# A change to a kernel

A Trainium2 kernel in raw Bass. Each change is traced through the code before it is run; then its result is given, and at the end why.

## The inputs

From the reference program:

~~~python
D_MODEL = 2048
BATCH = 1
SEQ = 512
DEPTH = 1
DEC_BATCH = 8
DEC_SEQ = 8
PAST_LEN = 4096
PAGE_SIZE = 128
D_SSM = D_MODEL // 2
SSM_GROUP_CH = 16
SSM_GROUPS = D_SSM // SSM_GROUP_CH
SSM_STATE = 64
DT_MIN = 1e-3
DT_MAX = 1e-1
D_CONV = D_MODEL // 2
CONV_WIDTH = 3
N_IN = 2 * D_SSM + 4 * D_CONV + 2 * D_MODEL
SPLIT_POINTS = (D_SSM, 2 * D_SSM, 2 * D_SSM + D_CONV, 2 * D_SSM + 2 * D_CONV,
                2 * D_SSM + 3 * D_CONV, 2 * D_SSM + 4 * D_CONV,
                2 * D_SSM + 4 * D_CONV + D_MODEL)
DN_ALPHA = (2 * DEPTH) ** 0.25
DN_BETA = (8 * DEPTH) ** -0.25
LN_EPS = 1e-5
kernel_name = 's5_shortconv_gated_hybrid_step'
_drawn_inputs = setup_inputs
def setup_inputs(seed: int = 0) -> dict:
    key = jax.random.key(seed)
    ks = jax.random.split(key, 24)
    f32 = jnp.float32
    nrm = lambda k, shape, s: jax.random.normal(k, shape, f32) * s
    G, P, GC = SSM_GROUPS, SSM_STATE, SSM_GROUP_CH
    x_prompt = nrm(ks[0], (BATCH, SEQ, D_MODEL), 1.0)
    x_sample = nrm(ks[1], (DEC_BATCH, DEC_SEQ, D_MODEL), 1.0)
    state_ssm_re = nrm(ks[2], (DEPTH, DEC_BATCH, G, P), 0.3)
    state_ssm_im = nrm(ks[3], (DEPTH, DEC_BATCH, G, P), 0.3)
    state_conv = nrm(ks[4], (DEPTH, DEC_BATCH, CONV_WIDTH - 1, D_CONV), 1.0)
    w_in = nrm(ks[5], (DEPTH, D_MODEL, N_IN), D_MODEL ** -0.5)
    ssm_a_re = -0.5 + nrm(ks[6], (DEPTH, G, P), 0.01)
    n_idx = jnp.arange(P, dtype=f32) * math.pi
    ssm_a_im = n_idx + nrm(ks[7], (DEPTH, G, P), 0.01)
    ssm_log_dt = jax.random.uniform(ks[8], (DEPTH, G), f32,
                                    math.log(DT_MIN), math.log(DT_MAX))
    ssm_b_re = nrm(ks[9], (DEPTH, G, P, GC), (2 * GC) ** -0.5)
    ssm_b_im = nrm(ks[10], (DEPTH, G, P, GC), (2 * GC) ** -0.5)
    ssm_c_re = nrm(ks[11], (DEPTH, G, GC, P), P ** -0.5)
    ssm_c_im = nrm(ks[12], (DEPTH, G, GC, P), P ** -0.5)
    ssm_d = nrm(ks[13], (DEPTH, D_SSM), 1.0)
    w_glu = nrm(ks[14], (DEPTH, D_SSM, D_SSM), D_SSM ** -0.5)
    w_out_a = nrm(ks[15], (DEPTH, D_SSM, D_MODEL), DN_BETA * D_SSM ** -0.5)
    conv_w = nrm(ks[16], (DEPTH, CONV_WIDTH, D_CONV), CONV_WIDTH ** -0.5)
    w_out_c = nrm(ks[17], (DEPTH, D_CONV, D_MODEL), DN_BETA * D_CONV ** -0.5)
    w_o = nrm(ks[18], (DEPTH, D_MODEL, D_MODEL), DN_BETA * D_MODEL ** -0.5)
    ln_g = 1.0 + nrm(ks[19], (DEPTH, D_MODEL), 0.01)
    ln_b = nrm(ks[20], (DEPTH, D_MODEL), 0.01)
    return {'x_prompt': x_prompt, 'x_sample': x_sample,
            'state_ssm_re': state_ssm_re, 'state_ssm_im': state_ssm_im,
            'state_conv': state_conv, 'w_in': w_in,
            'ssm_a_re': ssm_a_re, 'ssm_a_im': ssm_a_im, 'ssm_log_dt': ssm_log_dt,
            'ssm_b_re': ssm_b_re, 'ssm_b_im': ssm_b_im,
            'ssm_c_re': ssm_c_re, 'ssm_c_im': ssm_c_im, 'ssm_d': ssm_d,
            'w_glu': w_glu, 'w_out_a': w_out_a, 'conv_w': conv_w,
            'w_out_c': w_out_c, 'w_o': w_o, 'ln_g': ln_g, 'ln_b': ln_b}
def setup_inputs(seed=0):
    import zlib
    import numpy as np
    out = dict(_drawn_inputs(seed))
    spreads = {}
    factors = {'ssm_a_re': 4.312,
     'ssm_c_re': 5.743,
     'ssm_c_im': 5.844,
     'w_glu': 4.853,
     'ln_g': 5.808,
     'ln_b': 5.738}
    for name, (base, spread) in spreads.items():
        noise = np.random.default_rng([zlib.crc32(name.encode()), seed]).standard_normal(out[name].shape)
        drawn = base * np.exp(spread * noise) if base else spread * noise
        out[name] = __import__('jax').numpy.asarray(drawn.astype(out[name].dtype))
    for name, factor in factors.items():
        out[name] = (out[name] * factor).astype(out[name].dtype)
    return out
~~~

## The kernel

This version passes the check below. Parts that the changes do not touch are left out, as marked.

~~~python
import numpy as np
import concourse.bass as bass
import concourse.mybir as mybir
from concourse.alu_op_type import AluOpType as ALU
F32 = mybir.dt.float32
F32R = mybir.dt.float32r
I32 = mybir.dt.int32
ACT = mybir.ActivationFunctionType
P = 128
D_MODEL = 2048
D_SSM = 1024
D_CONV = 1024
# ... lines 13 to 15 left out
TOK = SEQ + DEC_B * DEC_T
TH = TOK // 2
KH = 8
KX = D_MODEL // P
NB = 8
GC = 16
STATE = 64
GROUPS = 64
ALPHA = float(2.0 ** 0.25)
LN_EPS = 1e-5
GELU_C = 0.044715
GELU_S = 2.0 * float(np.sqrt(2.0 / np.pi))
T = 8
# ... lines 29 to 34 stand in the diff
BLK = GROUPS // NG
COLS = NG * CH
ENDS = 1 + DEC_B
# ... lines 38 to 40 left out
SETUP = GROUPS + STATE
KROW = (T - 1) * GC + T * GC
H_U = 0
# ... lines 44 to 58 stand in the diff
LN2_LO = -2.12194440e-4
TWO_PI = 2.0 * np.pi
PI_A = 6.28125
PI_B = float(np.float32(np.round((TWO_PI - PI_A) * 2.0 ** 20) / 2.0 ** 20))
PI_C = float(TWO_PI - PI_A - PI_B)
PI_LESS = 3.1415925
# ... lines 65 to 70 stand in the diff
    def mark(self, ins):
        ins.then_inc(self.sem, 1)
        self.k += 1
    def value(self):
        return self.k
def build(nc, d):
    sb = lambda name, shape, dt=F32: nc.alloc_sbuf_tensor(name, shape, dt)
    sem = nc.alloc_semaphore
    w_raw = sb("w_raw", [P, NW, KH * P])
    w_hi = [sb(f"w_hi{i}", [P, KH * P], F32R) for i in range(NW)]
    w_lo = [sb(f"w_lo{i}", [P, KH * P], F32R) for i in range(NW)]
# ... lines 82 to 89 left out
    base = nc.sbuf_base + (-nc.sbuf_base) % 32
    end = nc.sbuf_usable_end
    class Region:
        def __init__(self, at):
            self.at = at
        def __call__(self, name, shape, dt=F32):
            t = nc.alloc_sbuf_tensor_at(name, shape, dt, offset=self.at)
            self.at += -(-4 * int(np.prod(shape[1:])) // 32) * 32
            assert self.at <= end, (name, self.at, end)
            return t
# ... lines 100 to 112 left out
    x0 = r.at
    xh = r("xh", [P, KX, TOK], F32R)
    xl = r("xl", [P, KX, TOK], F32R)
    s0 = r.at
# ... lines 117 to 141 left out
    c0 = r.at
# ... lines 143 to 146 left out
    setup_top = r.at
    out_st = [r(f"out_st{i}", [P, TOK]) for i in range(4)]
# ... lines 149 to 151 left out
    r = Region(s0)
    x_raw = r("x_raw", [P, KX, TOK])
    r = Region(max(s1, r.at))
# ... lines 155 to 159 left out
    pw = r("pw", [P, 9, 2, SETUP])
    tt = [r(f"tt{i}", [P, 8 * GROUPS]) for i in range(2)]
# ... lines 162 to 179 stand in the diff
    gc_in = [r(f"gc_in{i}", [P, TOK]) for i in range(2)]
# ... lines 181 to 191 stand in the diff
    acc_d = r("acc_d", [P, TOK])
    acc_q = r("acc_q", [P, TOK])
    sq = [r(f"sq{i}", [P, TOK]) for i in range(2)]
    assert r.at <= r2 + 4 * 8 * TOK
    o_st = r("o_st", [P, 8, TH])
    r = Region(r2 + 4 * KX * TOK)
# ... lines 198 to 200 left out
    acc = nc.alloc_psum_tensor("acc", [P, 2, 2, 512], F32)
    s_ps = nc.alloc_psum_tensor("s_ps", [P, 3, 512], F32)
    k_ps = nc.alloc_psum_tensor("k_ps", [P, 512], F32)
    def d_ps(t):
        return s_ps[:, t, 0:TH]
    def q_ps(t):
        return k_ps[:, 0:TH] if t else s_ps[:, 2, 0:TH]
    def halves_of(ps):
        return ps[:, :, 0:TH]
    def two(ap):
        return ap.rearrange("p (t n) -> p t n", t=2)
    def of_half(x, t):
        return x[:, t * TH:(t + 1) * TH]
# ... lines 214 to 227 left out
    y_dram = nc.dram_tensor("y_dram", [NB, P, TOK], F32, kind="Internal").ap()
    yc_dram = nc.dram_tensor("yc_dram", [NB, P, TOK], F32, kind="Internal").ap()
    sz_dram = nc.dram_tensor("sz_dram", [NB, P, TOK], F32, kind="Internal").ap()
    sg_dram = nc.dram_tensor("sg_dram", [2 * KX, P, TOK], F32, kind="Internal").ap()
    mq_dram = nc.dram_tensor("mq_dram", [T, GROUPS, 2 * STATE], F32, kind="Internal").ap()
    k_dram = nc.dram_tensor("k_dram", [2, BLK, 2, P, KROW], F32, kind="Internal").ap()
    raw_loaded = [sem(f"raw_loaded{i}") for i in range(NW)]
    hi_ready = sem("hi_ready")
# ... lines 236 to 238 left out
    lo_ready = sem("lo_ready")
    half_done = sem("half_done")
# ... lines 241 to 281 left out
    hl_ready = sem("hl_ready")
    y_done = sem("y_done")
    y_evac = sem("y_evac")
    y_sum = sem("y_sum")
    y_arg = sem("y_arg")
    y_sig = sem("y_sig")
    y_made = sem("y_made")
    y_stored = sem("y_stored")
# ... lines 290 to 297 left out
    g_sig = sem("g_sig")
    out_stored = [sem(f"out_stored{i}") for i in range(4)]
    y_loaded = [sem(f"y_loaded{i}") for i in range(2)]
    yh_ready = sem("yh_ready")
    yl_ready = sem("yl_ready")
# ... lines 303 to 323 left out
    mean_ready = sem("mean_ready")
    var_ready = sem("var_ready")
# ... lines 326 to 331 stand in the diff
    ones_ready = sem("ones_ready")
    MATS = 16 * 4
    U_LOAD = 16 * T
    LT_LOAD = 16 * T * 2
    block = nc.Block()
    blk = block.__enter__()
# ... lines 338 to 348 stand in the diff
                sp.dma_start(w_raw[:, 0, 0:W_FIRST], d["w"][0][:, 0:W_FIRST]).then_inc(first_loaded, 16)
            if k == 1:
                sp.dma_start(w_raw[:, 0, W_FIRST:], d["w"][0][:, W_FIRST:]).then_inc(raw_loaded[0], 16)
        for k in range(1, 4):
            sp.dma_start(x_raw[:, 4 * k:4 * k + 4, :],
                         d["xT"][4 * k:4 * k + 4].rearrange("k p n -> p k n")).then_inc(x_loaded[3 + k], 16)
            load_half(k)
# ... lines 356 to 364 left out
        for part in range(2):
            for b in range(BLK):
                sp.dma_start(k_dram[part, b, :, :, 0:KROW - T * GC].rearrange("x p n -> p x n"), zeros[:, :, :]).then_inc(zeros_stored, 16)
        def store_out(n, ready, count, dst):
            sp.wait_ge(ready, count)
            sp.dma_start(dst, out_st[n % 4][:, :]).then_inc(out_stored[n % 4], 16)
        for h in range(H_U, H_CONV):
            load_half(h + 4)
            if h % 4 >= 2:
# ... lines 374 to 380 stand in the diff
                sp.wait_ge(yc_ready, n + 1)
                sp.dma_start(yc_dram[n], conv_t[n % 2][:, :]).then_inc(yc_stored[n % 2], 16)
            if H_ZA + 3 <= h < H_G + 3 and (h - H_ZA) % 2 == 1:
                n = (h - H_ZA - 3) // 2
                store_out(n, za_ready, n + 1, sz_dram[n])
# ... lines 386 to 402 stand in the diff
            sp.dma_start(gc_in[n % 2][:, :], yc_dram[n]).then_inc(gc_loaded[n % 2], 16)
        def load_sz(n):
# ... lines 405 to 407 left out
        def load_sg(m):
# ... lines 409 to 412 left out
            elif m < 2:
# ... lines 414 to 416 left out
            sp.dma_start(sg_in[m % 4][:, :], sg_dram[m]).then_inc(sg_loaded[m % 4], 16)
        for s in range(2):
# ... lines 419 to 424 stand in the diff
        for h in range(H_GLU, H_OUTC):
            load_half(h + 4)
            n = h - H_GLU
# ... lines 428 to 432 left out
        for h in range(H_OUTC, H_O):
            load_half(h + 4)
# ... lines 435 to 437 left out
        def load_x(m):
            t, n = divmod(m, KX)
            sp.dma_start(x_slot(m), of_half(d["xT"][n], t)).then_inc(xin_loaded[m % 4], 16)
        def store(m):
            t, n = divmod(m, KX)
            sp.wait_ge(out_ready, m + 1)
            sp.dma_start(of_half(d["outT"][n], t), o_st[:, m % 8, :]).then_inc(y_out[m % 8], 16)
# ... lines 445 to 456 left out
        sp.wait_ge(hh_ready, BLK)
# ... lines 458 to 466 left out
    def _(pool):
# ... lines 468 to 501 left out
        def load_lt(b):
# ... lines 503 to 505 left out
            for part, to in enumerate((lth, ltl)):
                src = k_dram[part, b].rearrange("x (q c) n -> c (x q) n", q=4)
                for j in range(T):
                    at = KROW - T * GC - GC * j
# ... lines 510 to 535 left out
    def _(pe):
        used = [0, 0]
        def fresh(par):
            if used[par]:
                pe.wait_ge(acc_free[par], used[par])
            used[par] += 1
        def half(h, par, mh_, ml_, k0, first, last, per_block=None, ts=(0, 1)):
            if h:
                pe.wait_ge(lo_ready, h + 1)
            else:
                pe.wait_ge(first_lo, 1)
            s = h % NW
            for k in range(KH):
                if h == 0 and k * P == W_FIRST:
                    pe.wait_ge(lo_ready, 1)
                if per_block is not None:
                    per_block(k0 + k)
                wh = w_hi[s][:, k * P:(k + 1) * P]
                wl = w_lo[s][:, k * P:(k + 1) * P]
                for n, (w, m) in enumerate(((wh, mh_), (wh, ml_), (wl, mh_))):
                    for t in ts:
                        ins = pe.matmul(acc[:, par, t, 0:TH], w, m[:, k0 + k, t * TH:(t + 1) * TH],
                                        start=first and k == 0 and n == 0,
                                        stop=last and k == KH - 1 and n == 2)
            ins.then_inc(half_done, 1)
        def x_there(k):
            pe.wait_ge(xl_ready, k + 1)
        def y_there(k):
            pe.wait_ge(yl_ready, k + 1)
        def out_of(g):
            return s_ps[:, g // 3, g % 3 * 2 * CH:(g % 3 + 1) * 2 * CH]
        def states_in(b):
            pe.wait_ge(lbl_ready, b + 1)
            pe.wait_ge(ul_ready, b + 1)
            if b:
                pe.wait_ge(y_sum, b)
            for g in range(NG):
                u = u2[:, g, :, :].rearrange("p x n -> p (x n)")
                pe.matmul(out_of(g), lbh[:, g, :], u, start=True, stop=False)
                ins = pe.matmul(out_of(g), lbl[:, g, :], u, start=False, stop=True)
            ins.then_inc(v_done, 1)
        def taps(b):
# ... lines 578 to 580 left out
            for g in range(NG):
                x, q = divmod(g, 4)
                ins = pe.matmul(k_ps[32 * q:32 * q + 32, x * P:(x + 1) * P], bbar[:, g, :],
                                lc[:, g, 0:T, :].rearrange("p t c -> p (t c)"), start=True, stop=True)
            ins.then_inc(k_done, 1)
        def outputs(b):
            pe.wait_ge(hl_ready, b + 1)
# ... lines 588 to 590 left out
            for g in range(NG):
# ... lines 592 to 597 left out
                ins = pe.matmul(o, cl, v, start=False, stop=True)
            ins.then_inc(y_done, 1)
        pe.wait_ge(zeros_ready, 1)
        z = zeros[:, :, :].rearrange("p x n -> p (x n)").bitcast(F32R)
        for _ in range(WARM):
            pe.matmul(k_ps[:, 0:z.shape[1]], z[:, 0:P], z, start=True, stop=True)
        for h in range(H_U, H_CONV):
            if h % 4 < 2:
# ... lines 606 to 612 stand in the diff
            if (b := ssm_step(h, 16)) is not None:
                outputs(b)
            par = (h // 2) % 2
# ... lines 616 to 621 stand in the diff
                pe.wait_ge(gcl_ready, NB)
            if h == H_OUTA:
                pe.wait_ge(gal_ready, NB)
            if h < H_OUTC:
                half(h, h % 2, yh, yl, 0, True, True, y_there if h == H_GLU else None)
            elif h < H_OUTA:
                half(h, h % 2, gch, gcl, 0, True, True)
            else:
                half(h, h % 2, gah, gal, 0, True, True)
        def merged_there(k):
            pe.wait_ge(ml_ready, k + 1)
        def sum_features(ps, src, t, start=True, stop=True):
            return pe.matmul(ps(t), ones[:, :], of_half(src, t), start=start, stop=stop)
# ... lines 635 to 645 left out
            sum_features(d_ps, r_all[:, KX - 1, :], 1, start=False).then_inc(sums_done, 1)
            pe.wait_ge(sq_ready, 2 * KX)
            sum_features(q_ps, sq[(KX - 1) % 2], 1, start=False).then_inc(sums_done, 1)
# ... lines 649 to 662 stand in the diff
    def _(act):
# ... lines 664 to 673 stand in the diff
        x_high(0)
        act.wait_ge(first_loaded, 16)
        act.activation(w_hi[0][:, 0:W_FIRST], w_raw[:, 0, 0:W_FIRST], ACT.Copy).then_inc(first_hi, 1)
        x_high(1)
        act.wait_ge(raw_loaded[0], 16)
        act.activation(w_hi[0][:, W_FIRST:], w_raw[:, 0, W_FIRST:], ACT.Copy).then_inc(hi_ready, 1)
        for k in range(2, KH):
            x_high(k)
        split(1)
        def scan_steps(h):
            if (b := ssm_step(h, 16)) is not None:
                act.wait_ge(y_done, b + 1)
                if b:
                    act.wait_ge(y_stored, U_LOAD * b)
                for y, o in zip(in_banks(y_pre), of_scan(0)):
                    act.activation(y, o, ACT.Copy).then_inc(y_evac, 1)
            if (b := ssm_step(h, 5)) is not None:
                act.wait_ge(lc_ready, b + 1)
                if b:
                    act.wait_ge(y_done, b)
                act.activation(lch[:, :, :, :].rearrange("p g t c -> p g (t c)"),
                               lc[:, :, 1:, :].rearrange("p g t c -> p g (t c)"), ACT.Copy).then_inc(lch_ready, 1)
# ... lines 696 to 699 left out
            if (b := ssm_step(h, 6)) is not None:
                act.wait_ge(u_loaded, U_LOAD * (b + 1))
                act.activation(uh, u_raw[:, :, :], ACT.Copy).then_inc(uh_ready, 1)
            if (b := ssm_step(h, 7)) is not None:
# ... lines 704 to 706 left out
                for v, o in zip(in_banks(v_st), of_scan(0)):
                    act.activation(v, o, ACT.Copy).then_inc(v_evac, 1)
# ... lines 709 to 714 left out
            if (b := ssm_step(h, 9)) is not None:
# ... lines 716 to 718 left out
                act.activation(k_hi[:, :, :], k_st[:, :, :], ACT.Copy).then_inc(kh_ready, 1)
            if (b := ssm_step(h, 14)) is not None:
# ... lines 721 to 723 left out
                act.activation(hh[:, :, CP:], h0[:, 0, b * NG:(b + 1) * NG, :], ACT.Copy).then_inc(hh_ready, 1)
            if (b := ssm_step(h, 19)) is not None:
                act.wait_ge(y_arg, b + 1)
                act.activation(scr[0][:, 0:COLS], scr[0][:, 0:COLS], ACT.Sigmoid, scale=GELU_S).then_inc(y_sig, 1)
        for h in range(H_U, H_CONV):
# ... lines 729 to 738 left out
            if h % 4 >= 2:
                s, n = h % 2, h // 4 * 2 + h % 2
                act.wait_ge(half_done, h + 1)
                if n >= 2:
                    act.wait_ge(u_stored[s], 16 * (n // 2))
                act.activation(two(u_stage[s][:, :]), halves_of(acc[:, s]), ACT.Copy).then_inc(u_evac, 1)
# ... lines 745 to 747 left out
        for h in range(H_CONV, H_ZA):
            split(h + 2)
            n, l = divmod(h - H_CONV, 8)
            if l == 1:
                act.wait_ge(half_done, h + 1)
                if n:
                    act.wait_ge(yc_ready, n)
                act.activation(two(conv_c[:, :]), halves_of(acc[:, 0]), ACT.Copy).then_inc(cc_ready, 1)
                act.wait_ge(cc_ready, n + 1)
                act.sem_inc(acc_free[0], 1)
            if l == 5:
                act.wait_ge(q_read, n + 1)
                q = q_pad[:, :].rearrange("p (j k) -> p j k", k=CH)
                act.activation(last_conv[:, n, :, :], q[:, T:T + 2, CP - 1:], ACT.Copy).then_inc(conv_last, 1)
            if l == 7:
                act.wait_ge(half_done, h + 1)
                act.activation(two(gate_t[:, :]), halves_of(acc[:, 1]), ACT.Sigmoid).then_inc(z_sig, 1)
            scan_steps(h)
        for h in range(H_ZA, H_G):
            split(h + 2)
            if h % 2:
                n = (h - H_ZA) // 2
                act.wait_ge(half_done, h + 1)
                if n >= 4:
                    act.wait_ge(out_stored[n % 4], 16 * (n // 4))
                act.activation(two(out_st[n % 4][:, :]), halves_of(acc[:, n % 2]), ACT.Sigmoid).then_inc(za_sig, 1)
            scan_steps(h)
# ... lines 775 to 792 stand in the diff
        for h in range(H_GLU, H_OUTC):
            split(h + 2)
            n = h - H_GLU
            if n == 0:
                act.wait_ge(half_done, H_GLU)
            gc_high(n)
            act.wait_ge(half_done, h + 1)
            if n:
                act.wait_ge(ya_ready, n)
            act.activation(two(sig_t[:, :]), halves_of(acc[:, h % 2]), ACT.Sigmoid).then_inc(glu_sig, 1)
# ... lines 803 to 805 left out
            act.activation(gah[:, n, :], y_f[:, :], ACT.Copy).then_inc(gah_ready, 1)
        def merged_high(k):
            act.wait_ge(merged_ready, k + 1)
            act.activation(mh[:, k, :], merged[:, k, :], ACT.Copy).then_inc(mh_ready, 1)
        for h in range(H_OUTC, H_O):
            split(h + 2)
            if h > H_OUTA:
                if h == H_OUTA + 1:
                    act.wait_ge(half_done, H_OUTA)
                merged_high(h - H_OUTA - 1)
        merged_high(KX - 1)
        def square(t, n):
            act.wait_ge(d_ready, t * KX + n + 1)
            act.activation(of_half(sq[n % 2], t), of_half(r_all[:, n, :], t), ACT.Square).then_inc(sq_ready, 1)
        def mean_of(t):
            act.wait_ge(sums_done, 2 * t + 1)
            act.activation(of_half(mean, t), d_ps(t), ACT.Copy, scale=1.0 / D_MODEL).then_inc(mean_ready, 1)
        def root(t):
            act.wait_ge(var_ready, t + 1)
            act.activation(of_half(rstd, t), of_half(rstd, t), ACT.Sqrt, bias=eps[:, 0:1]).then_inc(std_ready, 1)
# ... lines 826 to 832 left out
        for h in range(H_O, H_END):
# ... lines 834 to 837 left out
            if u == 4:
                act.wait_ge(pivot_sum, t + 1)
                act.activation(of_half(pivot, t), d_ps(t), ACT.Copy, scale=1.0 / P).then_inc(pivot_ready, 1)
# ... lines 841 to 844 left out
            if q == O_PER + 2:
                mean_of(0)
            if q == O_PER + 4:
# ... lines 848 to 855 left out
    def _(dve):
        own = Steps(dve_step)
        def link(ins):
            own.mark(ins)
            dve.wait_ge(dve_step, own.value())
        def split(h):
# ... lines 862 to 869 stand in the diff
            dve.wait_ge(xh_ready, k + 1)
            dve.tensor_tensor(xl[:, k, :], x_raw[:, k, :], xh[:, k, :].bitcast(F32), ALU.subtract)\
# ... lines 872 to 875 left out
        dve.tensor_tensor(w_lo[0][:, 0:W_FIRST], w_raw[:, 0, 0:W_FIRST], w_hi[0][:, 0:W_FIRST].bitcast(F32),
                          ALU.subtract).then_inc(first_lo, 1)
        x_low(1)
        dve.wait_ge(hi_ready, 1)
        dve.tensor_tensor(w_lo[0][:, W_FIRST:], w_raw[:, 0, W_FIRST:], w_hi[0][:, W_FIRST:].bitcast(F32),
                          ALU.subtract).then_inc(lo_ready, 1)
        for k in range(2, KH):
            x_low(k)
        split(1)
        A_RE, A_IM = a_par[:, 0, :], a_par[:, 1, :]
        def exp_reduce(x, n):
            link(dve.tensor_scalar(s_k[:, 0:n], x, LOG2E, None, ALU.mult))
            link(dve.tensor_scalar(s_k[:, 0:n], s_k[:, 0:n], MAGIC, None, ALU.add))
            link(dve.tensor_scalar(s_k[:, 0:n], s_k[:, 0:n], MAGIC, None, ALU.subtract))
            link(dve.scalar_tensor_tensor(s_f[:, 0:n], s_k[:, 0:n], -LN2_HI, x, ALU.mult, ALU.add))
# ... lines 891 to 919 left out
        def product(out, a, by, shape):
            n = int(np.prod(shape[1:]))
            t0, t1 = (t[0:shape[0], 0:n] for t in tt)
            if len(shape) > 2:
                t0, t1 = (t.rearrange("p (m n) -> p m n", n=shape[2]) for t in (t0, t1))
            link(dve.tensor_tensor(t0, a[0], by[0], ALU.mult))
            link(dve.tensor_tensor(t1, a[1], by[1], ALU.mult))
            link(dve.tensor_tensor(out[0], t0, t1, ALU.subtract))
            link(dve.tensor_tensor(t0, a[0], by[1], ALU.mult))
            link(dve.tensor_tensor(t1, a[1], by[0], ALU.mult))
            link(dve.tensor_tensor(out[1], t0, t1, ALU.add))
        def powers(t, n, m):
            to = [t[:, m + 1:2 * m + 1, c, :] for c in (0, 1)]
            of = [t[:, 1:m + 1, c, :] for c in (0, 1)]
# ... lines 934 to 1131 left out
        for h in range(H_U, H_CONV):
# ... lines 1133 to 1180 left out
            if h == 15:
# ... lines 1182 to 1184 left out
                dve.wait_ge(zeros_stored, 16 * 2 * BLK)
# ... lines 1186 to 1193 left out
        for h in range(H_CONV, H_ZA):
# ... lines 1195 to 1197 left out
            if l == 3:
# ... lines 1199 to 1203 left out
                dve.wait_ge(half_done, h + 1)
# ... lines 1205 to 1216 left out
            if l == 5:
                dve.wait_ge(half_done, h + 1)
                link(dve.tensor_tensor(two(ct[:, :]), two(ct[:, :]), halves_of(acc[:, 0]), ALU.mult))
                free(0)
            if l == 7:
                dve.wait_ge(half_done, h + 1)
                dve.wait_ge(z_sig, n + 1)
                link(dve.tensor_tensor(two(gate_t[:, :]), two(gate_t[:, :]), halves_of(acc[:, 1]), ALU.mult))
                free(1)
                dve.tensor_tensor(ct[:, :], ct[:, :], gate_t[:, :], ALU.mult).then_inc(yc_ready, 1)
            scan_steps(h)
        for h in range(H_ZA, H_G):
            split(h + 2)
            if h % 2:
                n = (h - H_ZA) // 2
                o = out_st[n % 4]
                dve.wait_ge(half_done, h + 1)
                dve.wait_ge(za_sig, n + 1)
                dve.tensor_tensor(two(o[:, :]), two(o[:, :]), halves_of(acc[:, n % 2]), ALU.mult)\
                   .then_inc(za_ready, 1)
# ... lines 1237 to 1250 stand in the diff
            dve.wait_ge(gch_ready, n + 1)
            dve.tensor_tensor(gcl[:, n, :], gc_in[n % 2][:, :], gch[:, n, :].bitcast(F32), ALU.subtract)\
# ... lines 1253 to 1255 left out
            else:
                dve.wait_ge(yl_ready, NB)
            link(dve.tensor_tensor(y_f[:, :], yh[:, n, :].bitcast(F32), yl[:, n, :].bitcast(F32), ALU.add))
# ... lines 1259 to 1263 left out
            dve.tensor_tensor(gal[:, n, :], y_f[:, :], gah[:, n, :].bitcast(F32), ALU.subtract).then_inc(gal_ready, 1)
        def merged_low(k):
            dve.wait_ge(mh_ready, k + 1)
            dve.tensor_tensor(ml[:, k, :], merged[:, k, :], mh[:, k, :].bitcast(F32), ALU.subtract)\
               .then_inc(ml_ready, 1)
        for h in range(H_OUTC, H_O):
            split(h + 2)
            m = h - H_OUTC
            dve.wait_ge(half_done, h + 1)
# ... lines 1273 to 1279 left out
            else:
# ... lines 1281 to 1283 left out
                dve.tensor_tensor(merged[:, n, :], merged[:, n, :], sg, ALU.add).then_inc(merged_ready, 1)
# ... lines 1285 to 1287 left out
        def take_r(t, n):
            m = t * KX + n
            dve.wait_ge(xin_loaded[m % 4], 16 * (m // 4 + 1))
            dve.scalar_tensor_tensor(of_half(r_all[:, n, :], t), x_slot(m), ALPHA, acc[:, n % 2, t, 0:TH],
                                     ALU.mult, ALU.add).then_inc(r_ready, 1)
            dve.wait_ge(r_ready, m + 1)
            free(n % 2)
        def take_d(t, n):
            last = KX - 1 - t
            out, ad, aq, q = (of_half(x, t) for x in (r_all[:, n, :], acc_d, acc_q, sq[n % 2]))
            dve.tensor_tensor(out, out, of_half(pivot, t), ALU.subtract).then_inc(d_ready, 1)
# ... lines 1299 to 1314 left out
        def variance(t):
            r_, m_, mr = (of_half(x, t) for x in (rstd, mean, mean_r))
# ... lines 1317 to 1320 left out
        def one_over(t):
            r_, m_, mr = (of_half(x, t) for x in (rstd, mean, mean_r))
# ... lines 1323 to 1356 left out
def kernel(x_prompt, x_sample, state_ssm_re, state_ssm_im, state_conv, w_in, ssm_a_re, ssm_a_im,
# ... lines 1358 to 1364 left out
    xT = np.ascontiguousarray(tokens.T).reshape(KX, P, TOK)
# ... lines 1366 to 1387 left out
    def both_ways(re, im):
        own, other = np.concatenate([re, im], 0), np.concatenate([im, re], 0)
# ... lines 1390 to 1431 left out
~~~

## The check

Each version is built for the chip and then run in the instruction-level simulator with its race detector on. The run must end, and the outputs must be finite and agree with the reference within bounds. A version can fail by a data race, a semaphore race, a deadlock, NaN or inf, wrong values, a read of memory that it has not written, or a refusal by the build. The simulator fills memory that was never written with NaN and refuses most reads of bytes that still belong to an earlier tile.

## Change 1, to the kernel above

~~~diff
--- before.py
+++ after.py
@@ -29,6 +29,7 @@
 CH = TOK // T
 CP = SEQ // T
 NG = 8
+NSG = 7
 NW = 3
 W_FIRST = 2 * P
 WARM = 26
@@ -44,15 +45,21 @@
 H_CONV = H_U + 2 * NB
 H_ZA = H_CONV + 8 * NB
 H_G = H_ZA + 2 * NB
-H_GLU = H_G + 4 * KX
+H_S = H_G + 4 * (KX - NSG)
+H_GLU = H_S + 7 * NSG
 H_OUTC = H_GLU + NB
 H_OUTA = H_OUTC + KX
 H_O = H_OUTA + KX
 O_PER = 2 * KX
+W_LESS = 3 * NSG
 H_END = H_O + 2 * O_PER
 SSM0 = H_CONV
 SSM_PER = 12
-Y_LOAD = H_GLU - NB - 1
+KINDS = ("A11", "A12", "S2", "S1", "S3", "S4", "A22")
+UNIT_AT = {(kind, n): H_S + 7 * n + i for n in range(NSG) for i, kind in enumerate(KINDS)}
+X_SUMS = H_S - 10
+Y_LOAD = UNIT_AT["A11", NSG - 1]
+Y_STEP = (1, 2, 3, 4, 5, 5, 6, 6)
 MAGIC = 12582912.0
 LOG2E = 1.4426950408889634
 LN2_HI = 0.693359375
@@ -65,6 +72,14 @@
 def ssm_step(h, off):
     b, r = divmod(h - off - SSM0, SSM_PER)
     return b if r == 0 and 0 <= b < BLK else None
+def unit_of(h):
+    return KINDS[(h - H_S) % 7], (h - H_S) // 7
+SUM_STEP = {"S3": -2, "S2": -1, "S1": 0, "S4": 1}
+def sum_count(kind, n):
+    return sum(1 for k, at in SUM_STEP.items() for v in range(NSG)
+               if 7 * v + at < 7 * n + SUM_STEP[kind]) + 1
+def raw_count(h):
+    return sum(1 for g in range(h % NW, h + 1, NW) if not H_S <= g < H_GLU)
 class Steps:
     def __init__(self, sem):
         self.sem, self.k = sem, 0
@@ -162,18 +177,35 @@
     mq = r("mq", [64, T, 2, STATE])
     assert r.at <= setup_top
     u_stage = out_st
+    r = Region(base)
+    s_raw = [r(f"s_raw{i}", [P, KH * P]) for i in range(6)]
+    assert r.at <= x0
+    x_st = [nc.alloc_sbuf_tensor_at(f"x_st{i}", [P, 2, TOK], F32, offset=r.at - 2 * 4 * KH * P + 8 * i * TOK) for i in range(2)]
+    y_in = [nc.alloc_sbuf_tensor_at(f"y_in{i}", [P, TOK], F32, offset=r.at - 2 * 4 * KH * P + 4 * i * TOK) for i in range(2)]
     r = Region(s0)
+    x2h = r("x2h", [P, KX, TOK], F32R)
+    x2l = r("x2l", [P, KX, TOK], F32R)
+    keep = [r(f"keep{i}", [P, TH]) for i in range(3)]
+    assert r.at <= setup_top
+    def raw_of(kind, n):
+        if kind == "S2":
+            return w_raw[:, 2, :]
+        i = {"A11": 0, "S3": 0, "A21": 1, "S1": 1, "A12": 2, "S4": 2, "A22": 3}[kind]
+        if n % 2 == 0:
+            return s_raw[i][:, :]
+        return s_raw[4 + i][:, :] if i < 2 else w_raw[:, i - 2, :]
+    r = Region(x0)
     yh = r("yh", [P, NB, TOK], F32R)
+    gch = r("gch", [P, NB, TOK], F32R)
     yl = r("yl", [P, NB, TOK], F32R)
-    y_in = [r(f"y_in{i}", [P, TOK]) for i in range(2)]
-    r2 = r.at
-    merged = r("merged", [P, KX, TOK])
-    r = Region(x0)
-    gch = r("gch", [P, NB, TOK], F32R)
     gcl = r("gcl", [P, NB, TOK], F32R)
+    assert r.at <= s0
+    r = Region(s0)
     gah = r("gah", [P, NB, TOK], F32R)
     gal = r("gal", [P, NB, TOK], F32R)
-    assert r.at <= s0
+    r2 = r.at + 2 * 4 * TOK
+    r = Region(r2)
+    merged = r("merged", [P, KX, TOK])
     r = Region(base)
     sz_in = [r(f"sz_in{i}", [P, TOK]) for i in range(2)]
     sig_t = r("sig_t", [P, TOK])
@@ -181,11 +213,12 @@
     sg_in = gc_in + sz_in
     y_f = y_in[0]
     assert r.at <= x0
-    mh = nc.alloc_sbuf_tensor_at("mh", [P, KX, TOK], F32R, offset=x0)
-    ml = nc.alloc_sbuf_tensor_at("ml", [P, KX, TOK], F32R, offset=s0)
-    r = Region(x0 + 4 * KX * TOK)
+    r = Region(x0)
+    mh = r("mh", [P, KX, TOK], F32R)
+    ml = r("ml", [P, KX, TOK], F32R)
+    r = Region(s0)
     r_all = r("r_all", [P, KX, TOK])
-    assert r.at <= s0
+    assert r.at <= r2
     r = Region(r2)
     x_in = [r(f"x_in{i}", [P, TOK]) for i in range(2)]
     pivot = r("pivot", [P, TOK])
@@ -326,6 +359,20 @@
     std_ready = sem("std_ready")
     rstd_ready = sem("rstd_ready")
     norm_ready = sem("norm_ready")
+    xs_loaded = [sem(f"xs_loaded{i}") for i in range(2)]
+    xs_sums = sem("xs_sums")
+    xs_high = sem("xs_high")
+    xs_low = sem("xs_low")
+    group_loaded = {(kind, p): sem(f"group_{kind}_{p}") for kind in ("A11", "A12", "A21", "A22") for p in range(2)}
+    weight_sum = sem("weight_sum")
+    s_kept = sem("s_kept")
+    e_ready = sem("e_ready")
+    f_ready = sem("f_ready")
+    g_ready = sem("g_ready")
+    c11_ready = sem("c11_ready")
+    c12_ready = sem("c12_ready")
+    c21_ready = sem("c21_ready")
+    c22_ready = sem("c22_ready")
     out_ready = sem("out_ready")
     y_out = [sem(f"y_out{i}") for i in range(8)]
     small_stored = sem("small_stored")
@@ -338,11 +385,34 @@
     @blk.sync
     def _(sp):
         def load_half(h):
-            if h >= H_END:
+            if h >= H_END or H_S <= h < H_GLU:
                 return
-            if h >= NW:
+            if H_GLU <= h < H_GLU + NW:
+                odd = NSG - 1 - (NSG - 1 - 1) % 2
+                last = (UNIT_AT["S4", odd], UNIT_AT["A22", odd], UNIT_AT["S3", NSG - 1])[h % NW]
+                sp.wait_ge(lo_ready, last + 1)
+            elif h >= NW:
                 sp.wait_ge(lo_ready, h - NW + 1)
-            sp.dma_start(w_raw[:, h % NW, :], d["w"][h if h < H_O + O_PER else h - O_PER]).then_inc(raw_loaded[h % NW], 16)
+            at = h if h < H_S else h - W_LESS
+            sp.dma_start(w_raw[:, h % NW, :], d["w"][at if h < H_O + O_PER else at - O_PER]).then_inc(raw_loaded[h % NW], 16)
+        def load_group(kind, n):
+            after = {"A11": "S3", "A21": "S1", "A12": "S4", "A22": "A22"}
+            if n >= 2:
+                sp.wait_ge(lo_ready, UNIT_AT[after[kind], n - 2] + 1)
+            elif n == 1 and kind in ("A11", "A21"):
+                sp.wait_ge(xs_low, KH)
+            elif n == 1:
+                sp.wait_ge(lo_ready, H_S)
+            else:
+                sp.wait_ge(hl_ready, BLK)
+            k = ("A11", "A12", "A21", "A22").index(kind)
+            sp.dma_start(raw_of(kind, n), d["w"][H_S + 4 * n + k]).then_inc(group_loaded[kind, n % 2], 16)
+        def load_pair(j):
+            sp.wait_ge(hl_ready, BLK)
+            if j >= 2:
+                sp.wait_ge(xs_low, j - 1)
+            for i in range(2):
+                sp.dma_start(x_st[j % 2][:, i, :], d["xT"][j + i * KH]).then_inc(xs_loaded[j % 2], 16)
         for k in range(4):
             sp.dma_start(x_raw[:, k, :], d["xT"][k]).then_inc(x_loaded[k], 16)
             if k == 0:
@@ -374,7 +444,7 @@
                 s, n = h % 2, h // 4 * 2 + h % 2
                 sp.wait_ge(u_evac, n + 1)
                 sp.dma_start(u_dram[n], u_stage[s][:, :]).then_inc(u_stored[s], 16)
-        for h in range(H_CONV, H_GLU):
+        for h in range(H_CONV, H_S):
             load_half(h + 4)
             if H_CONV + 9 <= h < H_ZA + 9 and (h - H_CONV) % 8 == 1:
                 n = (h - H_CONV) // 8 - 1
@@ -386,17 +456,35 @@
             if h >= H_G + 3 and (h - H_G) % 2 == 1:
                 n = (h - H_G - 3) // 2
                 store_out(NB + n, g_sig, n + 1, sg_dram[n])
-            if Y_LOAD <= h < Y_LOAD + NB:
-                n = h - Y_LOAD
-                if n == 0:
-                    sp.wait_ge(y_made, BLK)
-                    sp.wait_ge(y_stored, U_LOAD * (BLK - 1))
-                if n == NB - 1:
-                    sp.wait_ge(y_stored, U_LOAD * BLK)
-                if n >= 2:
-                    sp.wait_ge(yl_ready, n - 1)
-                sp.dma_start(y_in[n % 2][:, :], y_dram[n]).then_inc(y_loaded[n % 2], 16)
-        store_out(NB + 2 * KX - 1, g_sig, 2 * KX, sg_dram[2 * KX - 1])
+            if X_SUMS - 2 <= h < X_SUMS - 2 + KH:
+                load_pair(h - X_SUMS + 2)
+            if h == H_S - 4:
+                for kind in ("A11", "A21", "A22", "A12"):
+                    load_group(kind, 0)
+        first = 2 * (KX - NSG)
+        store_out(NB + first - 1, g_sig, first, sg_dram[first - 1])
+        for kind in ("A11", "A21", "A22", "A12"):
+            load_group(kind, 1)
+        def load_y(n):
+            if n < 2:
+                sp.wait_ge(y_stored, U_LOAD * BLK)
+                sp.wait_ge(lo_ready, UNIT_AT["S1", NSG - 2] + 1)
+            else:
+                sp.wait_ge(yl_ready, n - 1)
+            sp.dma_start(y_in[n % 2][:, :], y_dram[n]).then_inc(y_loaded[n % 2], 16)
+        for h in range(H_S, H_GLU):
+            load_half(h + 4)
+            kind, n = unit_of(h)
+            of = {"S3": "A11", "S1": "A21", "S4": "A12", "A22": "A22"}
+            if kind in of and n + 2 < NSG:
+                load_group(of[kind], n + 2)
+            for i, step in enumerate(Y_STEP):
+                if h == Y_LOAD + max(step - 1, 0):
+                    load_y(i)
+            if kind == "A12" and n or h == H_GLU - 1:
+                v = n if h == H_GLU - 1 else n - 1
+                for m in (first + 2 * v, first + 2 * v + 1):
+                    store_out(NB + m, g_sig, m + 1, sg_dram[m])
         def load_gc(n):
             if n >= 2:
                 sp.wait_ge(gcl_ready, n - 1)
@@ -419,6 +507,7 @@
             sp.wait_ge(yc_stored[s], 16 * NB // 2)
         for s in range(4):
             sp.wait_ge(out_stored[s], 16 * (NB + 2 * KX) // 4)
+        sp.wait_ge(lo_ready, H_GLU)
         for n in range(2):
             load_sz(n)
             load_gc(n)
@@ -606,7 +695,7 @@
                 fresh(h % 2)
             half(h, h % 2, xh, xl, (h // 2) % 2 * KH, h % 4 < 2, h % 4 >= 2,
                  x_there if h < 4 and h % 2 == 0 else None)
-        for h in range(H_CONV, H_GLU):
+        for h in range(H_CONV, H_S):
             if (b := ssm_step(h, 7)) is not None:
                 states_in(b)
                 taps(b)
@@ -616,6 +705,43 @@
             if h % 2 == 0:
                 fresh(par)
             half(h, par, xh, xl, h % 2 * KH, h % 2 == 0, h % 2 == 1)
+        def product(h, ps, m):
+            (mh_, ml_), k0, t = m
+            pe.wait_ge(lo_ready, h + 1)
+            for k in range(KH):
+                wh = w_hi[h % NW][:, k * P:(k + 1) * P]
+                wl = w_lo[h % NW][:, k * P:(k + 1) * P]
+                for i, (w, x) in enumerate(((wh, mh_), (wh, ml_), (wl, mh_))):
+                    ins = pe.matmul(ps, w, of_half(x[:, k0 + k, :], t), start=k == 0 and i == 0,
+                                    stop=k == KH - 1 and i == 2)
+            ins.then_inc(half_done, 1)
+        x1, x2 = (xh, xl), (x2h, x2l)
+        for h in range(H_S, H_GLU):
+            kind, n = unit_of(h)
+            if kind == "A11":
+                pe.wait_ge(y_sum, BLK)
+                if n:
+                    pe.wait_ge(s_kept, n)
+                product(h, s_ps[:, 0, 0:TH], (x1, 0, 0))
+            if kind == "A12":
+                if n:
+                    pe.wait_ge(c11_ready, n)
+                product(h, s_ps[:, 1, 0:TH], (x1, KH, 0))
+            if kind == "S2":
+                pe.wait_ge(xs_low, KH)
+                if n:
+                    pe.wait_ge(e_ready, n)
+                product(h, s_ps[:, 2, 0:TH], (x2, 0, 0))
+            if kind == "S1":
+                fresh(1)
+                product(h, acc[:, 1, 0, 0:TH], (x2, 0, 1))
+            if kind == "S3":
+                product(h, acc[:, 1, 1, 0:TH], (x2, KH, 1))
+            if kind == "S4":
+                fresh(0)
+                product(h, acc[:, 0, 0, 0:TH], (x1, KH, 1))
+            if kind == "A22":
+                product(h, acc[:, 0, 1, 0:TH], (x2, KH, 0))
         for h in range(H_GLU, H_O):
             fresh(h % 2)
             if h == H_OUTC:
@@ -649,14 +775,14 @@
         for h in range(H_O, H_END):
             t, u = divmod(h - H_O, O_PER)
             if u % 4 < 2:
-                fresh(h % 2)
+                fresh(u % 2)
             if u == 4:
                 pe.wait_ge(ones_ready, 1)
                 pe.wait_ge(r_ready, t * KX + 1)
                 sum_features(d_ps, r_all[:, 0, :], t).then_inc(pivot_sum, 1)
             if t and u == 2:
                 sums_first()
-            half(h, h % 2, mh, ml, (u // 2) % 2 * KH, u % 4 < 2, u % 4 >= 2,
+            half(h, u % 2, mh, ml, (u // 2) % 2 * KH, u % 4 < 2, u % 4 >= 2,
                  merged_there if h in (H_O, H_O + 2) else None, ts=(t,))
         sums_last()
     @blk.scalar
@@ -664,10 +790,19 @@
         def split(h):
             if h >= H_END:
                 return
-            act.wait_ge(raw_loaded[h % NW], 16 * (h // NW + 1))
+            raw = w_raw[:, h % NW, :]
+            if H_S <= h < H_GLU:
+                kind, n = unit_of(h)
+                raw = raw_of(kind, n)
+                if kind in ("A11", "A12", "A22"):
+                    act.wait_ge(group_loaded[kind, n % 2], 16 * (n // 2 + 1))
+                else:
+                    act.wait_ge(weight_sum, sum_count(kind, n))
+            else:
+                act.wait_ge(raw_loaded[h % NW], 16 * raw_count(h))
             if h >= NW:
                 act.wait_ge(half_done, h - NW + 1)
-            act.activation(w_hi[h % NW][:, :], w_raw[:, h % NW, :], ACT.Copy).then_inc(hi_ready, 1)
+            act.activation(w_hi[h % NW][:, :], raw, ACT.Copy).then_inc(hi_ready, 1)
         def x_high(k):
             act.wait_ge(x_loaded[k if k < 4 else 3 + k // 4], 16)
             act.activation(xh[:, k, :], x_raw[:, k, :], ACT.Copy).then_inc(xh_ready, 1)
@@ -775,18 +910,46 @@
         def y_high(n):
             act.wait_ge(y_loaded[n % 2], 16 * (n // 2 + 1))
             act.activation(yh[:, n, :], y_in[n % 2][:, :], ACT.Copy).then_inc(yh_ready, 1)
-        for h in range(H_G, H_GLU):
+        def out_free(m):
+            act.wait_ge(out_stored[m % 4], 16 * ((m + NB) // 4))
+        for h in range(H_G, H_S):
             split(h + 2)
-            if Y_LOAD < h <= Y_LOAD + NB:
-                y_high(h - Y_LOAD - 1)
             if h % 2:
                 n = (h - H_G) // 2
                 act.wait_ge(half_done, h + 1)
-                act.wait_ge(out_stored[n % 4], 16 * ((n + NB) // 4))
+                out_free(n)
                 act.activation(two(out_st[n % 4][:, :]), halves_of(acc[:, n % 2]), ACT.Sigmoid).then_inc(g_sig, 1)
                 act.wait_ge(g_sig, n + 1)
                 act.sem_inc(acc_free[n % 2], 1)
             scan_steps(h)
+            if X_SUMS <= h < X_SUMS + KH:
+                j = h - X_SUMS
+                act.wait_ge(y_done, BLK)
+                act.wait_ge(xs_sums, j + 1)
+                for i in range(2):
+                    act.activation(x2h[:, j + i * KH, :], x_st[j % 2][:, i, :], ACT.Copy).then_inc(xs_high, 1)
+        first = 2 * (KX - NSG)
+        for h in range(H_S, H_GLU):
+            split(h + 2)
+            kind, n = unit_of(h)
+            m = first + 2 * n
+            if kind == "A11":
+                act.wait_ge(half_done, h + 1)
+                if n:
+                    act.wait_ge(c21_ready, n)
+                act.activation(keep[0][:, :], s_ps[:, 0, 0:TH], ACT.Copy).then_inc(s_kept, 1)
+            if kind == "S4":
+                act.wait_ge(c11_ready, n + 1)
+                act.wait_ge(c12_ready, n + 1)
+                act.activation(out_st[m % 4][:, :], out_st[m % 4][:, :], ACT.Sigmoid).then_inc(g_sig, 1)
+            if kind == "A22":
+                act.wait_ge(c22_ready, n + 1)
+                act.wait_ge(c21_ready, n + 1)
+                act.activation(out_st[(m + 1) % 4][:, :], out_st[(m + 1) % 4][:, :], ACT.Sigmoid).then_inc(g_sig, 1)
+            for i, step in enumerate(Y_STEP):
+                if h == Y_LOAD + step:
+                    act.wait_ge(half_done, Y_LOAD + 1)
+                    y_high(i)
         def gc_high(n):
             act.wait_ge(gc_loaded[n % 2], 16 * (n // 2 + 1))
             act.activation(gch[:, n, :], gc_in[n % 2][:, :], ACT.Copy).then_inc(gch_ready, 1)
@@ -862,8 +1025,19 @@
             if h >= H_END:
                 return
             dve.wait_ge(hi_ready, h + 1)
-            dve.tensor_tensor(w_lo[h % NW][:, :], w_raw[:, h % NW, :], w_hi[h % NW][:, :].bitcast(F32),
+            raw = raw_of(*unit_of(h)) if H_S <= h < H_GLU else w_raw[:, h % NW, :]
+            dve.tensor_tensor(w_lo[h % NW][:, :], raw, w_hi[h % NW][:, :].bitcast(F32),
                               ALU.subtract).then_inc(lo_ready, 1)
+        def weight_sums(h):
+            for kind, of, to in (("S3", "A11", "A21"), ("S2", "S3", "A22"), ("S1", "A21", "A22"), ("S4", "S2", "A12")):
+                n, r_ = divmod(h - H_S - SUM_STEP[kind], 7)
+                if r_ or not 0 <= n < NSG:
+                    continue
+                dve.wait_ge(lo_ready, h + 3)
+                if kind in ("S3", "S2"):
+                    dve.wait_ge(group_loaded[to, n % 2], 16 * (n // 2 + 1))
+                dve.tensor_tensor(raw_of(kind, n), raw_of(of, n), raw_of(to, n), ALU.add).then_inc(weight_sum, 1)
+                dve.wait_ge(weight_sum, sum_count(kind, n))
         def free(par):
             dve.sem_inc(acc_free[par], 1)
         def x_low(k):
@@ -1237,14 +1411,69 @@
                 dve.wait_ge(za_ready, n + 1)
                 free(n % 2)
             scan_steps(h)
-        for h in range(H_G, H_GLU):
+        def token_sums(j):
+            a, b = x_st[j % 2][:, 0, :], x_st[j % 2][:, 1, :]
+            b11, b12, b21, b22 = (of_half(x, t) for x in (a, b) for t in range(2))
+            dve.wait_ge(xs_loaded[j % 2], 32 * (j // 2 + 1))
+            link(dve.tensor_tensor(b22, b12, b22, ALU.subtract))
+            link(dve.tensor_tensor(b12, b11, b12, ALU.subtract))
+            link(dve.tensor_tensor(b11, b22, b11, ALU.subtract))
+            dve.tensor_tensor(b21, b21, b11, ALU.add).then_inc(xs_sums, 1)
+            dve.wait_ge(y_stored, U_LOAD * BLK)
+            dve.wait_ge(xs_high, 2 * j + 2)
+            own.mark(dve.tensor_tensor(x2l[:, j, :], x_st[j % 2][:, 0, :], x2h[:, j, :].bitcast(F32), ALU.subtract))
+            dve.tensor_tensor(x2l[:, j + KH, :], x_st[j % 2][:, 1, :], x2h[:, j + KH, :].bitcast(F32), ALU.subtract)\
+               .then_inc(xs_low, 1)
+        for h in range(H_G, H_S):
             split(h + 2)
             scan_steps(h)
-            if Y_LOAD < h <= Y_LOAD + NB:
-                n = h - Y_LOAD - 1
-                dve.wait_ge(yh_ready, n + 1)
-                dve.tensor_tensor(yl[:, n, :], y_in[n % 2][:, :], yh[:, n, :].bitcast(F32), ALU.subtract)\
-                   .then_inc(yl_ready, 1)
+            if X_SUMS <= h < X_SUMS + KH:
+                token_sums(h - X_SUMS)
+            weight_sums(h)
+        first = 2 * (KX - NSG)
+        def out_free(m):
+            dve.wait_ge(out_stored[m % 4], 16 * ((m + NB) // 4))
+        for h in range(H_S, H_GLU):
+            split(h + 2)
+            weight_sums(h)
+            kind, n = unit_of(h)
+            m = first + 2 * n
+            ps = {"A12": s_ps[:, 1, 0:TH], "S2": s_ps[:, 2, 0:TH], "S1": acc[:, 1, 0, 0:TH], "S3": acc[:, 1, 1, 0:TH],
+                  "S4": acc[:, 0, 0, 0:TH], "A22": acc[:, 0, 1, 0:TH]}.get(kind)
+            k_s, k_e, k_f = (t[:, :] for t in keep)
+            o1, o2 = out_st[m % 4], out_st[(m + 1) % 4]
+            if kind != "A11":
+                dve.wait_ge(half_done, h + 1)
+            if kind == "A12":
+                dve.wait_ge(s_kept, n + 1)
+                out_free(m)
+                dve.tensor_tensor(of_half(o1, 0), k_s, ps, ALU.add).then_inc(c11_ready, 1)
+            if kind == "S2":
+                dve.tensor_tensor(k_e, k_s, ps, ALU.add).then_inc(e_ready, 1)
+            if kind == "S1":
+                dve.wait_ge(e_ready, n + 1)
+                dve.tensor_tensor(k_f, k_e, ps, ALU.add).then_inc(f_ready, 1)
+            if kind == "S3":
+                dve.wait_ge(f_ready, n + 1)
+                out_free(m + 1)
+                dve.tensor_tensor(of_half(o2, 1), ps, k_f, ALU.subtract).then_inc(c22_ready, 1)
+                dve.wait_ge(c11_ready, n + 1)
+                dve.tensor_tensor(k_s, ps, k_e, ALU.subtract).then_inc(g_ready, 1)
+                dve.wait_ge(c22_ready, n + 1)
+                dve.wait_ge(g_ready, n + 1)
+                free(1)
+            if kind == "S4":
+                dve.tensor_tensor(of_half(o1, 1), k_f, ps, ALU.add).then_inc(c12_ready, 1)
+            if kind == "A22":
+                dve.tensor_tensor(of_half(o2, 0), k_s, ps, ALU.add).then_inc(c21_ready, 1)
+                dve.wait_ge(c12_ready, n + 1)
+                dve.wait_ge(c21_ready, n + 1)
+                free(0)
+            for i, step in enumerate(Y_STEP):
+                if h == Y_LOAD + step:
+                    dve.wait_ge(yh_ready, i + 1)
+                    dve.tensor_tensor(yl[:, i, :], y_in[i % 2][:, :], yh[:, i, :].bitcast(F32), ALU.subtract)\
+                       .then_inc(yl_ready, 1)
         for h in range(H_GLU, H_OUTC):
             split(h + 2)
             n = h - H_GLU
~~~

### Trace

1. Hunks in order.
   - Constants: `NSG = 7`, `H_S`, `W_LESS = 21`, `UNIT_AT`, `X_SUMS`, `Y_LOAD`, `Y_STEP`.
   - Helpers: `unit_of`, `sum_count`, `raw_count`.
   - Memory: `s_raw` (6) at `base`; `x_st` and `y_in` aliased onto its tail; `x2h`, `x2l`, `keep` at `s0`; `yh`/`gch`/`yl`/`gcl` now at `x0`; `gah`, `gal`, `ml`, `r_all` moved.
   - 22 new semaphores.
   - Sync: `load_half`, `load_group`, `load_pair`, `load_y`, a wait on `lo_ready` at `H_GLU`.
   - PE: `product` into `s_ps` banks 0-2 and four `acc` banks; parity `u % 2` in the last phase.
   - ACT: `split` source, `x2h`, `keep[0]`, in-place sigmoids, `y_high`.
   - DVE: `weight_sums`, `token_sums`, recombination, `yl`.

2. Numbers. NB = 8 and KX = 16, so H_CONV = 16, H_ZA = 80, H_G = 96, H_S = 96 + 36 = 132, H_GLU = 132 + 49 = 181, H_OUTC = 189, H_OUTA = 205, H_O = 221. Y_LOAD = 132 + 42 = 174. TOK = 576 (SEQ 512 plus 8 × 8), TH = 288.

3. Is the seven-product algebra right? `token_sums` leaves b22' = B12-B22, b12' = B11-B12, b11' = B12-B22-B11, b21' = B21+B12-B22-B11.
   - e = A11·B11 + S2·b11' = A11(B12-B22) + (A21+A22)(B12-B22-B11).
   - f = e + S1·b12' = A11(B12-B22) - (A21+A22)B22.
   - `ps - k_f` with S3·b22' gives A21·B12 + A22·B22, which is C22.
   - f + S4·B22 gives A11·B12 + A12·B22, which is C12.
   - `k_s = ps - k_e`, plus A22·b21', gives A21·B11 + A22·B21, which is C21.
   
   C11 is direct, so all four blocks are right.

4. Weight rows. `H_S + 4 * n + k` is feature 18+2n or 19+2n with K half 0 or 1, in the old pair order. Past the section, 181 - 21 = 160, the old H_GLU. The rows agree.

5. PSUM. A11 in `s_ps` bank 0 waits `s_kept`, A12 waits `c11_ready`, S2 waits `e_ready`; first use waits `y_sum` at BLK. S1 and S3 use `acc[:, 1, 0]` and `acc[:, 1, 1]`, separate banks, so DVE reading S1 while PE writes S3 does not collide. `free(1)` follows `c22_ready` and `g_ready`; `free(0)` follows `c12_ready` and `c21_ready`. One `fresh` meets one free per group. No conflict here.

6. `keep`. `k_s` is rewritten in S3 after `c11_ready`, and `e_ready` was waited at S1. ACT rewrites it for the next group after `c21_ready` n. `k_f` is read at S4, with `c12_ready` waited at A22 before the next S1. Each read after a write has its wait (`f_ready`, `g_ready`), as the DVE drain alone does not cover them.

7. `weight_sums` for group n. S3 forms at 7n-2 over the A11 raw, after `lo_ready` 7n+1 (relative), so A11 is already split. S2 forms at 7n-1 from S3, S1 at 7n over A21, S4 at 7n+1 over A12 after its split. `sum_count` orders them S3, S2, S1, S4 by group, matching DVE order. Group reloads wait for the lo split of S3, S1, S4 and A22 of n-2. These close.

8. Could Sync deadlock? At A12 of n it stores group n-1, whose g_sig needs products whose loads were issued at or before group n-3's iteration. No cycle shows.

9. Aliased staging, in bytes from `base`. Each `s_raw` is 8·128·4 = 4096, so r.at = 24576. `r.at - 2 * 4 * KH * P` = 16384, the start of `s_raw[4]`. `y_in[0]` covers 16384-18688, wholly inside `s_raw[4]`. `y_in[1]` covers 18688-20992, the rest of `s_raw[4]` and 512 bytes of `s_raw[5]`. `x_st` covers 16384-25600; the assert checks only 24576 against `x0`, whose lines are left out, so that stays open. Group 1 loads into `s_raw[4]` and `s_raw[5]` wait `xs_low` KH, which closes `x_st` against them.

10. Is `y_in` loaded only after the last user of `s_raw[4]`? `raw_of` returns `s_raw[4 + i]` for odd n and i < 2: i = 0 is A11/S3, i = 1 is A21/S1. The last odd group is n = 5, so `s_raw[4]` holds S3 of group 5 at the end. `KINDS` is A11, A12, S2, S1, S3, S4, A22: S1 of 5 is h = 132+35+3 = 170 and S3 of 5 is h = 171.

    `load_y` for n < 2 waits `sp.wait_ge(lo_ready, UNIT_AT["S1", NSG - 2] + 1)`, that is 171, meaning halves 0 to 170 are split. Half 171, S3 itself, needs `lo_ready` 172. The threshold covers `s_raw[5]` but falls one short for `s_raw[4]`.

11. Does another wait on Sync hold the load back? For n = 5, `n + 2 < NSG` is false, so no `load_group` runs there. `load_half(h + 4)` returns for h + 4 < 181, so it does nothing until h = 177. At h = 168 (A12 of 5) the stores of v = 4 wait `g_sig` up to 28, raised by ACT in its loop h = 166. The v = 5 stores come at h = 175, after `load_y(0)` at h = 174. `y_stored` at BLK is long met. So Sync reaches `load_y(0)` and goes when `lo_ready` = 171.

12. Engine side. DVE raises `lo_ready` to 171 at the `split(170)` of its loop h = 168. ACT's `split(171)`, which reads `raw_of("S3", 5)` = `s_raw[4]`, is in its loop h = 169 after `act.wait_ge(half_done, 169)`, when product 168 ends. DVE's `split(171)` then reads the same bytes after `hi_ready` 172. Neither waits on `y_loaded` and the DMA waits on neither. Bytes 16384-18688 are thus written by DMA and read by ACT and DVE with no order. `load_y(1)` follows with the same waits and overlaps the rest of `s_raw[4]`.

13. Remaining places. `yh` and `yl` lie over `xh` and `xl` chunks 0-7; after the last A11 only chunks 8-15 of `x1` are used (A12, S4), and `act.wait_ge(half_done, Y_LOAD + 1)` closes that. `gch` waits half_done 181. The `w_raw` reload at H_GLU waits S4 of 5 for slot 0, A22 of 5 for slot 1, S3 of 6 for slot 2, which cover the last readers. The base tiles wait `lo_ready` H_GLU. Parity in left-out GLU/OUTC lines on DVE cannot be checked, nor can the earlier tenants of `base` and `s0`.

14. Weighing. The missing order between the `y_in` loads and the split of S3 in group 5 is present on every schedule, since no semaphore links them; the detector should report it. If undetected, S3 of group 5 would be corrupted and give wrong gate values. The open `x_st` end is only possible. Forecast: a data race on `s_raw[4]`/`y_in`.

Verdict before the run: it fails with a data race (chance of passing: 5 in 100).

### Result

The version failed with a data race.

~~~text
RaceCondition: Single-core race (core 0)
WRITE(y_in0_121) without proper synchronization with prior op READ(s_raw4_117) which is Activation instruction #386, but this WRITE is only synchronized with Activation instructions through #385. The current op is SDMA packets on HWDGE queue of SP (qSPDynamicHW) engines 0,1,2,3,4,5,6,7,8,9,10,11,12,13,14,15 (#260 on engine 0).
Prior Instruction I-14669 : ACT Activation wait:S[half_done]>=169 out=[dt.float32r@w_hi0_set:[[1024, 128], [1, 1024]]] in=[dt.float32@s_raw4_117_set:[[1024, 128], [1, 1024]], 0, 1, 0] func=ActivationFunctionType.Copy  update:S[hi_ready]++1
Current Instruction I-643 :  SP DMACopy wait:S[lo_ready]>=171 out=[dt.float32@y_in0_121_set:[[576, 128], [1, 576]]] in=[dt.float32@y_dram_set:[[576, 128], [1, 576]]] queue=qSPDynamicHW mode=Copy oob_is_err=True cce_op=AluOpType.bypass single_packet=False ant_dge_precooked=True  update:S[y_loaded0]+=16
~~~

## Trying a fix

Steps 10 to 12 found this. The message's prior read of `s_raw4_117`, issued after `half_done` 169, is ACT's split of half 171, S3 of group 5; the write to `y_in0_121` is `load_y(0)` under `lo_ready>=171`. It needs 172, which also covers `y_in[1]`.

~~~diff
--- before.py
+++ after.py
@@ -469,5 +469,5 @@
             if n < 2:
                 sp.wait_ge(y_stored, U_LOAD * BLK)
-                sp.wait_ge(lo_ready, UNIT_AT["S1", NSG - 2] + 1)
+                sp.wait_ge(lo_ready, UNIT_AT["S3", NSG - 2] + 1)
             else:
                 sp.wait_ge(yl_ready, n - 1)
~~~

The wait becomes `lo_ready` 172. DVE reaches it only after `hi_ready` 172, so both splits of S3 of group 5 are done, and S1 of that group was split before. DVE raises it in its loop at h = 169, before either engine needs `y_loaded` at h = 175, so no cycle arises. The remaining risk is a later fault hidden so far, chiefly the left-out DVE frees once `H_GLU` and `H_OUTC` have become odd. Chance of passing: 82 in 100.

The patched version passed the check.

The run confirms the wait on half 171; it proves nothing about a chip, where the patched version was not run. The patch cures the fault. `y_in[1]` also overlaps `s_raw[4]`, so the shared wait is not excess order. It gives up only the overlap of both loads with the split of S3 of group 5. Placing `y_in` clear of `s_raw` is another remedy, if space allows. The forecast's worry about DVE frees guessed at left-out lines; the check met no such fault.

## Why change 1 failed

A wait for a count of `lo_ready` covers the halves below that count, so a load over a shared slot that is ordered by this count alone has to count its last tenant. Before the change `y_in` lay after `yh` and `yl` in the region at `s0`, away from the weight halves, so its loads needed no such count. The Trainium skill's overview calls unsynchronised concurrent access to one memory a real hazard; on a chip S3 could be split from `y` data (not run).

The trace in hindsight. The forecast of the trace was right. Steps 9 to 12 decided it and hold. Step 9 left open whether `x_st`, ending at 25600, runs past `x0`, and step 13 left open the parity in left-out lines and the earlier tenants of `base` and `s0`. The patched version keeps all of these and meets the check, so no fault shows there in the simulator; that says nothing about the chip.

To carry over. When a change lays a new buffer over an older one, list every tenant of each overlapped slot and check that the waits before the first write cover the last use, read or write, of each, not just of one slot.
